# A change to a kernel

A Trainium2 kernel in Tile. Each change is traced through the code before it is run; then its result is given, and at the end why.

## The inputs

From the reference program:

~~~python
D_MODEL = 2048
BATCH = 1
SEQ = 256
DEPTH = 1
CHUNK = 64
EPS = 1e-6
PLE_DIM = 256
POOL_WINDOWS = (2, 4, 8, 16)
POOL_WIDTH = D_MODEL // 2
POOL_GROUP_DIM = POOL_WIDTH // len(POOL_WINDOWS)
SGU_BLOCK = 128
SGU_GROUPS = 8
SGU_WIDTH = D_MODEL // 2
SGU_GROUP_DIM = SGU_WIDTH // SGU_GROUPS
N_IN = POOL_WIDTH + 2 * SGU_WIDTH
N_EXPERT_GROUPS = 4
EXPERTS_PER_GROUP = 8
N_EXPERTS = N_EXPERT_GROUPS * EXPERTS_PER_GROUP
TOP_K_EXPERT = 2
D_EXPERT = D_MODEL // 4
MOE_BLOCK_ROWS = 256
kernel_name = "hybrid_pool_sgu_hmoe_block"
_drawn_inputs = setup_inputs
def setup_inputs(seed: int = 0) -> dict:
    key = jax.random.key(seed)
    ks = jax.random.split(key, 32)
    L, D = DEPTH, D_MODEL
    def nrm(k, shape, fan_in):
        return jax.random.normal(k, shape, jnp.float32) * (fan_in ** -0.5)
    def gain(k, shape):
        return 1.0 + 0.02 * jax.random.normal(k, shape, jnp.float32)
    def bias(k, shape, scale=0.02):
        return scale * jax.random.normal(k, shape, jnp.float32)
    return {
        "x": jax.random.normal(ks[0], (BATCH, SEQ, D), jnp.float32),
        "p": jax.random.normal(ks[1], (DEPTH, BATCH, SEQ, PLE_DIM), jnp.float32),
        "g_mix": gain(ks[2], (L, D)),
        "w_in": nrm(ks[3], (L, D, N_IN), D),
        "w_pool": nrm(ks[4], (L, len(POOL_WINDOWS), POOL_GROUP_DIM, POOL_GROUP_DIM), POOL_GROUP_DIM),
        "pool_scale": gain(ks[5], (L, POOL_WIDTH)),
        "w_branch_a": nrm(ks[6], (L, POOL_WIDTH, D), POOL_WIDTH),
        "sgu_ln_g": gain(ks[7], (L, SGU_WIDTH)),
        "sgu_ln_b": bias(ks[8], (L, SGU_WIDTH)),
        "w_spatial": nrm(ks[9], (L, SGU_GROUPS, SGU_BLOCK, SGU_BLOCK), SGU_BLOCK),
        "b_spatial": gain(ks[10], (L, SGU_GROUPS, SGU_BLOCK)),
        "w_branch_b": nrm(ks[11], (L, SGU_WIDTH, D), SGU_WIDTH),
        "w_merge_gate": nrm(ks[12], (L, D, 2 * D), D),
        "b_merge_gate": bias(ks[13], (L, 2 * D)),
        "w_out": nrm(ks[14], (L, D, D), D),
        "g_ffn": gain(ks[15], (L, D)),
        "w_router_group": nrm(ks[16], (L, D, N_EXPERT_GROUPS), D),
        "b_router_group": bias(ks[17], (L, N_EXPERT_GROUPS), 0.01),
        "w_router_expert": nrm(ks[18], (L, N_EXPERT_GROUPS, D, EXPERTS_PER_GROUP), D),
        "b_router_expert": bias(ks[19], (L, N_EXPERT_GROUPS, EXPERTS_PER_GROUP), 0.01),
        "w_exp_gate": nrm(ks[20], (L, N_EXPERTS, D, D_EXPERT), D),
        "w_exp_up": nrm(ks[21], (L, N_EXPERTS, D, D_EXPERT), D),
        "w_exp_down": nrm(ks[22], (L, N_EXPERTS, D_EXPERT, D), D_EXPERT),
        "g_ple": gain(ks[23], (L, D)),
        "w_ple_gate": nrm(ks[24], (L, D, D), D),
        "b_ple_gate": bias(ks[25], (L, D)),
        "w_ple_up": nrm(ks[26], (L, PLE_DIM, D), PLE_DIM),
        "g_final": gain(ks[27], (D,)),
    }
def setup_inputs(seed=0):
    import zlib
    import numpy as np
    out = dict(_drawn_inputs(seed))
    spreads = {}
    factors = {'pool_scale': 3.132,
     'sgu_ln_g': 7.834,
     'sgu_ln_b': 4.728,
     'b_spatial': 4.494,
     'b_merge_gate': 3.975,
     'g_ffn': 3.009,
     'b_router_group': 6.767,
     'b_router_expert': 4.432,
     'g_ple': 8.0,
     'b_ple_gate': 8.0,
     'g_final': 2.822}
    for name, (base, spread) in spreads.items():
        noise = np.random.default_rng([zlib.crc32(name.encode()), seed]).standard_normal(out[name].shape)
        drawn = base * np.exp(spread * noise) if base else spread * noise
        out[name] = __import__('jax').numpy.asarray(drawn.astype(out[name].dtype))
    for name, factor in factors.items():
        out[name] = (out[name] * factor).astype(out[name].dtype)
    return out
~~~

## The kernel

This version passes the check below. Parts that the changes do not touch are left out, as marked.

~~~python
from collections import deque
import concourse.bass as bass
import concourse.tile as tile
from concourse import mybir
from concourse.bass import ds
F32 = mybir.dt.float32
F32R = mybir.dt.float32r
I32 = mybir.dt.int32
BF16 = mybir.dt.bfloat16
AF = mybir.ActivationFunctionType
OP = mybir.AluOpType
AX = mybir.AxisListType.X
D = 2048
T = 256
EPS = 1e-6
# ... lines 16 to 31 stand in the diff
        self.free = deque()
        self.todo = deque()
        self.ready = deque()
        self.wanted = 0
        self.kept = deque()
        self.passing = []
        self.retiring = False
    def want(self, src, shape):
        self.todo.append((src, shape))
    def pump(self, parts=1):
        while self.free and self.todo:
# ... lines 43 to 53 left out
            self.ready.append((page, view))
    def add(self, *pages, parts=1):
        for page in pages:
            passing = any(page is q for q in self.passing)
            if passing and self.retiring:
                continue
            if self.wanted and not passing:
                self.wanted -= 1
                self.kept.append(page)
            else:
                self.free.append(page)
        self.pump(parts)
    def keep(self, n):
        self.wanted += n
    def claim(self):
        return self.kept.popleft()
    def take(self):
        return self.ready.popleft()
class Flow:
    def __init__(self, nc, pool, bg, bufs=4, look=3):
        self.nc, self.bg = nc, bg
        self.bufs, self.look = bufs, look
        self.hi = [pool.tile([128, 512], F32R, name=f"whi{i}") for i in range(bufs)]
        self.lo = [pool.tile([128, 512], F32R, name=f"wlo{i}") for i in range(bufs)]
        self.n = 0
        self.fifo = deque()
    def push(self, src, mm, after=None):
# ... lines 81 to 83 left out
        hi, lo = self.hi[i], self.lo[i]
        nc.scalar.activation(hi, src, AF.Copy)
        nc.vector.tensor_tensor(lo, src, hi.bitcast(F32), op=OP.subtract)
        self.fifo.append((hi, lo, mm, after))
        if self.bg:
            self.bg.popleft()()
        while len(self.fifo) > self.look:
            self.pop()
    def pop(self):
        hi, lo, mm, after = self.fifo.popleft()
        mm(hi, lo)
        if after:
            after()
    def flush(self):
        while self.fifo:
            self.pop()
def body(tc, x, p, g_mix, w_in, w_pool, pool_scale, w_branch_a, sgu_ln_g, sgu_ln_b, w_spatial,
         b_spatial, w_branch_b, w_merge_gate, b_merge_gate, w_out, g_ffn, w_router_group,
         b_router_group, w_router_expert, b_router_expert, w_exp_gate, w_exp_up, w_exp_down,
# ... lines 103 to 105 left out
    mm = nc.tensor.matmul
    V_, S_, P_ = nc.vector, nc.scalar, nc.gpsimd
# ... lines 108 to 111 left out
    psum = tc.alloc_tile_pool(name="psum", bufs=1, space=bass.MemoryType.PSUM)
    PS = [psum.tile([128, 512], F32, name=f"ps{i}") for i in range(8)]
    cst = tc.alloc_tile_pool(name="cst", bufs=1, side="left")
    base = tc.alloc_tile_pool(name="base", bufs=1, side="left")
    pages = [base.tile([128, 2048], F32, name=f"page{i}") for i in range(N_BASE)]
    X = pages[:2]
    pg_ws, pg_wp, pg_pm, pg_t = pages[2:6]
    st = Stream(nc)
    bg = deque()
    def ple_pages(q):
        c0, w = CHUNKS[q]
        wg = w_ple_gate[0, c0:c0 + w].rearrange("(k p) c -> p k c", p=128)
        cols = 1024 if w == 256 else 512
# ... lines 125 to 131 stand in the diff
            st.want(kp(wi, j, c0, 512), (4, 512))
    for c in range(4):
        for c0 in (0, 2048):
            for j in range(4):
                st.want(kp(wm, j, c0 + 512 * c, 512), (4, 512))
            if c == 0:
                st.want(bcast(b_merge_gate, D, c0).rearrange("p (a b) -> p a b", a=1), (1, D))
        for w in (w_branch_a, w_branch_b):
            for j in range(2):
                st.want(kp(w[0], j, 512 * c, 512), (4, 512))
    for c in range(4):
        for j in range(4):
            st.want(kp(w_out[0], j, 512 * c, 512), (4, 512))
    for P in range(NP):
        if P == PPLE:
            for c in range(2):
                st.want(kp(w_ple_up[0], 0, 1024 * c, 1024, 2), (2, 1024))
        for w in (w_exp_gate, w_exp_up):
# ... lines 150 to 169 stand in the diff
    flow = Flow(nc, spl, bg)
    wk = tc.alloc_tile_pool(name="wk", bufs=1, side="left", reuse_waits="tile")
    V = [wk.tile([128, 1024], F32, name=f"v{b}") for b in range(2)]
    A = [wk.tile([128, 1024], F32, name=f"a{b}") for b in range(2)]
    U = [wk.tile([128, 1024], F32, name=f"u{b}") for b in range(2)]
    lnb = wk.tile([128, 2, 1024], F32, name="lnb")
    rt = tc.alloc_tile_pool(name="rt", bufs=1, side="right", reuse_waits="tile")
    hT = [rt.tile([128, 512], F32R, name=f"hT{k}") for k in range(16)]
    zT = [rt.tile([128, 512], F32R, name=f"zT{k}") for k in range(8)]
    gT = [rt.tile([128, 512], F32R, name=f"gT{k}") for k in range(8)]
# ... lines 180 to 186 left out
    at = 0
    for name, v, n in (("gmix", g_mix[0], 16), ("pscale", pool_scale[0], 8), ("gffn", g_ffn[0], 16),
                       ("gple", g_ple[0], 16), ("bs", b_spatial[0], 8)):
        S_.dma_start(VR[at:at + n, :], v if name == "bs" else v.rearrange("(r c) -> r c", c=128))
        rows[name] = at
        at += n
    VT = cst.tile([128, at], F32, name="VT")
# ... lines 194 to 203 left out
    ident = cst.tile([128, 128], F32, name="ident")
    V_.tensor_scalar(ident, jp, 0.0, None, op0=OP.is_equal)
    tri = cst.tile([128, 128], BF16, name="tri")
    V_.tensor_scalar(tri, jp, 0.0, None, op0=OP.is_gt)
# ... lines 208 to 212 left out
    def keep_warm(n):
        for i in range(n):
            nc.tensor.transpose(PS[4][:, 0:128], ident, ident)
    keep_warm(WARM[0])
    nc.tensor.transpose(PS[7][:, 0:16], VR[0:16, :], ident[0:16, 0:16])
    V_.tensor_copy(VT[:, 0:16], PS[7][:, 0:16])
    keep_warm(WARM[1])
    def vectors():
        nc.tensor.transpose(PS[7][:, 0:at], VR[0:at, :], ident[0:at, 0:at])
        V_.tensor_copy(VT[:, 16:at], PS[7][:, 16:at])
    iot = cst.tile([128, 2, CAP], F32, name="iot")
    P_.iota(iot, pattern=[[WIN, 2], [1, CAP]], base=0, channel_multiplier=0, allow_small_or_imprecise_dtypes=True)
    pid = cst.tile([128, NP], F32, name="pid")
    for h in range(2):
        P_.iota(pid[h * 64:(h + 1) * 64, :], pattern=[[2 * WIN, NP]], base=h * WIN,
# ... lines 228 to 232 left out
    qoff = cst.tile([128, NP], F32, name="qoff")
    P_.iota(qoff, pattern=[[2 * WIN, NP]], base=0, channel_multiplier=0, allow_small_or_imprecise_dtypes=True)
    def inv_rms(ss, name, scale=1.0 / D, n=2):
        y = sm(name, [128, n])
        P_.tensor_scalar(y, ss, scale, EPS, op0=OP.mult, op1=OP.add)
        P_.tensor_tensor(y, y, mhalf[:, 0:n], op=OP.pow)
        return y
    def vmax(dst, src):
        V_.tensor_reduce(dst, src, axis=AX, op=OP.max)
    def vsum(dst, src):
        V_.tensor_reduce(dst, src, axis=AX, op=OP.add)
    def split_to(dst, src, scale=None):
        if scale is None:
            S_.activation(dst[:, 0:T], src, AF.Copy)
            V_.tensor_tensor(dst[:, T:], src, dst[:, 0:T].bitcast(F32), op=OP.subtract)
        else:
            S_.activation(dst[:, 0:T], src, AF.Copy, scale=scale)
            V_.scalar_tensor_tensor(dst[:, T:], src, scale, dst[:, 0:T].bitcast(F32),
                                    op0=OP.mult, op1=OP.subtract)
    def transposes(ps, src, c):
        for b in range(2):
            nc.tensor.transpose(ps[:, b * 128:b * 128 + 128], src[b][:, c * 128:c * 128 + 128], ident)
    misc_n = [0]
    def misc():
        misc_n[0] += 1
        return PS[6 + misc_n[0] % 2]
# ... lines 259 to 263 left out
    def unit(act, evac):
# ... lines 265 to 268 left out
        banks = PS[2 * i], PS[2 * i + 1]
# ... lines 270 to 315 left out
    def sumsq(b, c):
        cs = slice(c * 512, c * 512 + 512)
# ... lines 318 to 342 left out
    def evac_gelu(dst, c):
        def f(b, banks):
            S_.activation(dst[b][:, c * 512:(c + 1) * 512], banks[b], AF.Gelu_apprx_tanh, scale=r0[:, b:b + 1])
        return f
    def ln(b):
# ... lines 348 to 354 left out
        def norm():
            V_.tensor_scalar(V[b], V[b], mv[:, 0:1], small[f"rl{b}"][:, 0:1], op0=OP.subtract, op1=OP.mult)
        def aff(i, h):
            hs = slice(h * 512, h * 512 + 512)
            return lambda: V_.tensor_tensor(V[b][:, hs], V[b][:, hs], lnb[:, i, hs], op=(OP.mult, OP.add)[i])
        return [stats, norm] + [aff(i, h) for i in range(2) for h in range(2)]
    def ws_prep(q):
        def f():
            ps = misc()
            for g in range(4):
                nc.tensor.transpose(ps[:, g * 128:(g + 1) * 128], ws_raw[:, 4 * q + g, :], ident)
            S_.activation(wsT[:, 4 * q:4 * q + 4, :], ps.rearrange("p (g t) -> p g t", g=4), AF.Copy)
            V_.memset(wsT[64:128, 4 * q:4 * q + 4, 0:64], 0.0)
        return f
    two = lambda f, banks: [lambda b=b: f(b, banks) for b in range(2)]
    def skew(*chains, step=1):
        def at(t):
            return lambda: [c[t - i * step]() for i, c in enumerate(chains) if 0 <= t - i * step < len(c)]
        return [at(t) for t in range(max(i * step + len(c) for i, c in enumerate(chains)))]
    rest = lambda: None
    bg.extend([rest] * 8 + [vectors] + [rest] * 7)
    bg.append(lambda: V_.tensor_copy(pt[3], jp))
    bg.append(small_inputs)
    for c in range(4):
        for b in range(2):
            bg.append(lambda b=b, c=c: sumsq(b, c))
    bg.append(r0_done)
    for g in range(4):
        bg.extend(pool_matrix(g))
    unit(hT, lambda banks: two(evac_gelu(V, 0), banks))
    bg.extend([ws_prep(0), ws_prep(1)])
    unit(hT, lambda banks: two(evac_gelu(V, 1), banks) + ln(0) + ln(1))
    zr = [[pg_t[:, (2 * i + k) * T:(2 * i + k + 1) * T] for k in range(2)] for i in range(2)]
    def pool_group(g):
        z = zr[g % 2]
        def win(k):
            ps = []
            def f0():
                ps.append(misc()[:, 0:T])
                cs = slice(g * 256 + k * 128, g * 256 + k * 128 + 128)
                mm(ps[0], A[0][:, cs], pm[:, g, 0:2, :], start=True, stop=False, skip_group_check=True)
                mm(ps[0][:, 128:T], A[1][:, cs], pm[:, g, 2, :], start=False, stop=True, skip_group_check=True)
            return [f0, lambda: S_.activation(z[k], ps[0], AF.Copy)]
        def prod(m):
            ps = []
            def f0():
                ps.append(misc()[:, 0:T])
                for k in range(2):
                    mm(ps[0], wp[:, g, k, m * 128:m * 128 + 128], z[k], start=(k == 0), stop=(k == 1))
            return [f0, lambda: split_to(zT[2 * g + m], ps[0], vec("pscale", 2 * g + m))]
        return skew(win(0), win(1)) + skew(prod(0), prod(1))
    def evac_a(c):
        def f(b, banks):
            S_.activation(A[b][:, c * 512:(c + 1) * 512], banks[b], AF.Copy, scale=r0[:, b:b + 1])
        return lambda banks: two(f, banks) + pool_group(2 * c) + pool_group(2 * c + 1)
    for c in range(2):
        unit(hT, evac_a(c))
    def evac_u(c):
        bank = {}
        def prod(b):
            def f():
                ps = bank[b] = misc()
                for i in range(4):
                    g = 4 * c + i
                    mm(ps[:, i * 128:i * 128 + 128], wsT[:, g, :], V[b][:, g * 128:g * 128 + 128], start=True, stop=True)
            return f
        def gate(b, h):
            def f():
                for i in (2 * h, 2 * h + 1):
                    g = 4 * c + i
                    gs = slice(g * 128, g * 128 + 128)
                    V_.scalar_tensor_tensor(U[b][:, gs], bank[b][:, i * 128:i * 128 + 128], vec("bs", g), U[b][:, gs],
                                            op0=OP.add, op1=OP.mult)
            return f
        def tr(k):
            ps = []
            def f():
                ps.append(misc()[:, 0:T])
                transposes(ps[0], U, k)
            return [f, lambda: split_to(gT[k], ps[0])]
        return lambda banks: (two(evac_gelu(U, c), banks) + [prod(0), gate(0, 0), gate(0, 1), prod(1), gate(1, 0), gate(1, 1)]
                              + skew(*[tr(4 * c + i) for i in range(4)], step=2))
    for c in range(2):
        bg.extend([lambda c=c: load_wr(2 * c), lambda c=c: load_wr(2 * c + 1)])
        unit(hT, evac_u(c))
    bg.append(lambda: load_wr(4))
# ... lines 441 to 447 stand in the diff
        def f(b, banks):
            return [lambda: V_.scalar_tensor_tensor(SG[i][b], banks[b], r0[:, b:b + 1],
                                                    bias[i][:, c * 512:(c + 1) * 512], op0=OP.mult, op1=OP.add),
                    lambda: S_.activation(SG[i][b], SG[i][b], AF.Sigmoid)]
        return lambda banks: skew(f(0, banks), f(1, banks))
    def evac_y(c, i):
        def f(b, banks):
            V_.tensor_tensor(SG[i][b], SG[i][b], banks[b], op=OP.mult)
        def add(b):
            V_.tensor_tensor(SG[0][b], SG[0][b], SG[1][b], op=OP.add)
        def tr(k):
            ps = []
            def f():
                ps.append(misc()[:, 0:T])
                transposes(ps[0], SG[0], k)
            return [f, lambda: split_to(MT[4 * c + k], ps[0])]
        return lambda banks: two(f, banks) + ([] if not i else [lambda b=b: add(b) for b in range(2)]
                                              + [rest] + skew(*[tr(k) for k in range(4)], step=2))
    for c in range(4):
# ... lines 467 to 470 left out
        if c == 0:
            drain()
            wk.release()
            mg = tc.alloc_tile_pool(name="mg", bufs=1, side="left", reuse_waits="tile")
            MT.extend(mg.tile([128, 512], F32R, name=f"mT{k}") for k in range(16))
            st.add(pg_ws, pg_wp, pg_pm)
        if c == 1:
            bg.append(wr_gain)
        unit(zT, evac_y(c, 0))
        if c == 3:
            last_y = evac_y(c, 1)
            def end_y(banks):
                nonlocal rt, more
                todo = last_y(banks)
# ... lines 485 to 492 stand in the diff
        else:
            unit(gT, evac_y(c, 1))
    ss1 = sm("ss1", [128, 2, 4])
    lg = PS[7][:, 0:72].rearrange("p (b e) -> p b e", b=2)
    def evac_out(c):
        cs = slice(c * 512, (c + 1) * 512)
        def add(b, banks):
            return [lambda: V_.tensor_tensor(X[b][:, cs], X[b][:, cs], banks[b], op=OP.add),
                    lambda: S_.activation(banks[b], X[b][:, cs], AF.Square, accum_out=ss1[:, b, c:c + 1])]
        def lay(b):
            S_.activation(XP[b].rearrange("t (k p) -> t k p", k=16)[:, :, 32 * c:32 * c + 32],
                          X[b][:, cs].rearrange("t (p k) -> t k p", k=16), AF.Copy)
        def route(i):
            ps = PS[6]
            xr = pg_t[:, i * 512:(i + 1) * 512]
            def tr():
                for kk in range(2):
                    transposes(ps[:, kk * T:kk * T + T], X, 4 * c + 2 * i + kk)
            def copy():
                if i:
                    S_.activation(xr, ps, AF.Copy)
                else:
                    V_.tensor_copy(xr, ps)
            def logits():
                for kk in range(2):
                    k = 4 * c + 2 * i + kk
                    for b in range(2):
                        mm(lg[:, b, :], xr[:, kk * T + b * 128:kk * T + b * 128 + 128], wr[:, k, :],
                           start=(k == 0 and b == 0), stop=(k == 15), skip_group_check=True)
            return [tr, copy, rest, logits]
        def route_half(b):
            ps, xr = PS[6 * b], pg_t[:, b * 512:(b + 1) * 512]
            def tr():
                for kk in range(4):
                    nc.tensor.transpose(ps[:, kk * 128:kk * 128 + 128], X[b][:, (12 + kk) * 128:(13 + kk) * 128], ident)
            def copy():
                if b:
                    V_.tensor_copy(xr, ps)
                else:
                    S_.activation(xr, ps, AF.Copy)
            def logits():
                for kk in range(4):
                    mm(lg[:, b, :], xr[:, kk * 128:kk * 128 + 128], wr[:, 12 + kk, :], start=False, stop=(kk == 3),
                       skip_group_check=True)
            return [tr, copy, logits]
        if c == 3:
            def last(banks):
                (add0, sq0), (add1, sq1) = (add(b, banks) for b in range(2))
                (tr0, copy0, lg0), (tr1, copy1, lg1) = (route_half(b) for b in range(2))
                return [add0, tr0, sq0, copy0, add1, tr1, copy1, sq1, lg0, lg1] + [lambda b=b: lay(b) for b in range(2)]
            return last
        return lambda banks: skew(add(0, banks), add(1, banks)) + skew(route(0), route(1), step=3) + [lambda b=b: lay(b) for b in range(2)]
    for c in range(4):
        unit(MT, evac_out(c))
    flow.flush()
    drain()
# ... lines 549 to 561 stand in the diff
    r1 = inv_rms(ms1, "r1")
    L = sm("L", [128, 2, 36])
    for b in range(2):
        V_.scalar_tensor_tensor(L[:, b, :], lg[:, b, :], r1[:, b:b + 1], rb,
                                op0=OP.mult, op1=OP.add)
    dbg("x1", X)
# ... lines 568 to 576 left out
    def eq(o, x, y):
        V_.tensor_tensor(o, x, y, op=OP.is_equal)
    def times(o, x, y):
        V_.tensor_tensor(o, x, y, op=OP.mult)
# ... lines 581 to 590 left out
    V_.scalar_tensor_tensor(Le2, oh1, -1e30, Le, op0=OP.mult, op1=OP.add)
# ... lines 592 to 600 left out
    V_.tensor_tensor(O, O1, O2, op=OP.add)
    flat = lambda t: t.rearrange("p (b g) e -> p b (g e)", b=2)
    Ob = flat(O)
    rk = PS[6][:, 128:128 + 64].rearrange("p (b e) -> p b e", b=2)
    mm(rk[:, 0, :], tri, Ob[:, 0, :], start=True, stop=True)
    mm(rk[:, 1, :], ones, Ob[:, 0, :], start=True, stop=False)
    mm(rk[:, 1, :], tri, Ob[:, 1, :], start=False, stop=True)
# ... lines 608 to 615 left out
    SQ = sm("SQ", [128, 2, 2, NP])
    def late_routing():
        for i in range(2):
            for b in range(2):
                V_.tensor_scalar(SQ[:, i, b, :], qoff, -1.0, SW[:, i, b:b + 1], op0=OP.mult, op1=OP.add)
        shg = sm("shg", [128, 2, 4])
        V_.tensor_tensor(shg, L[:, :, 0:4], gm[:, :, None].to_broadcast([128, 2, 4]), op=OP.subtract)
# ... lines 623 to 625 left out
        for m, t, o in zip((m1, m2), ms, mt):
# ... lines 627 to 632 left out
        V_.tensor_tensor(de, mt[1], mt[0], op=OP.subtract)
        S_.activation(de, de, AF.Exp)
        w1 = sm("w1", [128, 2])
        V_.tensor_scalar(w1, de, 1.0, None, op0=OP.add)
        V_.reciprocal(w1, w1)
        V_.tensor_tensor(SW[:, 2, :], w1, pg, op=OP.mult)
        V_.tensor_tensor(SW[:, 3, :], SW[:, 2, :], de, op=OP.mult)
        ct = PS[2][:, 0:NE]
        mm(ct, ones, Ob[:, 0, :], start=True, stop=False)
        mm(ct, ones, Ob[:, 1, :], start=False, stop=True)
# ... lines 643 to 646 left out
        for i in range(4):
            for b in range(2):
                mm((C0, C1)[i % 2][:, (i // 2) * T + b * 128:(i // 2) * T + b * 128 + 128],
                   SW[:, i, b:b + 1].to_broadcast([128, 128]), ident, start=True, stop=True)
        for i in range(2):
            S_.activation(ROW[:, i::2, :], (C0, C1)[i].rearrange("p (a t) -> p a t", a=2), AF.Copy)
        return ci
    Y0, Y1, C0, C1, T0, T1 = PS[2:]
    iotf = iot.rearrange("p a b -> p (a b)")
    hpage, X2, pp = [], X, []
    def onehots(s):
        for b in range(2):
            V_.tensor_scalar(OHd[:, b, :], iotf, s(0, b), None, op0=OP.is_equal)
        for b in range(2):
            V_.scalar_tensor_tensor(OHd[:, b, :], iotf, s(1, b), OHd[:, b, :], op0=OP.is_equal, op1=OP.add)
        for b in range(2):
            V_.tensor_scalar(OHd[:, b, :], OHd[:, b, :], r1[:, b:b + 1], None, op0=OP.mult)
    def dispatch(xt, j):
        ps = (T0, T1)[j % 2].rearrange("p (k s) -> p k s", k=4)
        for kk in range(4):
            for b in range(2):
                mm(ps[:, kk, :], XP[b][:, (4 * j + kk) * 128:(4 * j + kk + 1) * 128], OHd[:, b, :],
                   start=(b == 0), stop=(b == 1), skip_group_check=True)
        V_.tensor_tensor(xt[j], ps, gfp[:, 4 * j:4 * j + 4, None].to_broadcast([128, 4, 2 * CAP]), op=OP.mult)
# ... lines 671 to 692 stand in the diff
               skip_group_check=True)
    def take2():
        a, b = st.take(), st.take()
        return (a[0], b[0]), (a[1], b[1])
    def overflow(ci, xt, ht, spare):
        xf = xt[0].rearrange("p k s -> p (k s)")
        rows_of = xf[:, 0:T]
        wt = [spare[:, i * 512:(i + 1) * 512] for i in range(4)]
        n = sm("ovs", [128, 2, 2])
        pw = sm("ovp", [128, 2])
        v = nc.values_load(ci[0:1, 0:1], min_val=0, max_val=T)
        with tc.If(v > CAP):
            for w in range(1, T // CAP):
                V_.tensor_scalar(n, SW[:, 0:2, :], float(-w * CAP), None, op0=OP.add)
                V_.tensor_scalar(pw[:, 0:1], pid[:, 0:1], float(w * CAP), None, op0=OP.add)
                with tc.For_i(0, NP, 1) as P:
# ... lines 709 to 711 left out
                    slot_weights(pw[:, 0:1], pw[:, 1:2])
                    for acc, wx in ((PS[0], w_exp_gate), (PS[1], w_exp_up)):
                        wv = wx[0].rearrange("(q i) (p k) c -> q i k p c", i=2, k=16)
                        for k in range(16):
                            ws = []
                            for i in range(2):
# ... lines 718 to 726 stand in the diff
                        for k in range(4):
                            ws = []
                            for i in range(2):
                                ws.append(wt[(2 * k + i) % 4])
                                nc.sync.dma_start(ws[i], wv[ds(P, 1), i, k, :, cs].rearrange("q p c -> (q p) c"))
                            down(Y0, ht, k, ws)
                        S_.activation(hid, Y0, AF.Copy)
                        for b in range(2):
                            mm((C0, C1)[b], rows_of[:, b * 128:b * 128 + 128], hid, start=True, stop=True)
                            V_.tensor_tensor(X2[b][:, cs], X2[b][:, cs], (C0, C1)[b], op=OP.add)
                    V_.tensor_scalar(n, n, float(-2 * WIN), None, op0=OP.add)
                    V_.tensor_scalar(pw[:, 0:1], pw[:, 0:1], float(2 * WIN), None, op0=OP.add)
    def p_up():
        pr = [hpage[-1][:, 1536 + b * T:1536 + (b + 1) * T] for b in range(2)]
        pT = hpage[-1][:, 1024:1536]
        for b in range(2):
            S_.dma_start(pr[b], p[0, 0, b * 128:(b + 1) * 128, :])
        for k in range(2):
            transposes(C1[:, k * T:(k + 1) * T], pr, k)
        V_.tensor_copy(pT, C1)
        for c in range(2):
            page, view = st.take()
            for h in range(2):
                for b in range(2):
                    for k in range(2):
                        mm((C0, C1)[b], pT[:, k * T + b * 128:k * T + b * 128 + 128],
                           view[:, k, h * 512:(h + 1) * 512], start=(k == 0), stop=(k == 1))
                    S_.activation(pp[b][:, c * 1024 + h * 512:c * 1024 + (h + 1) * 512], (C0, C1)[b], AF.Copy)
            st.add(page)
    onehots(lambda i, b: SW[:, i, b:b + 1])
    dispatch(xT[0], 0)
# ... lines 758 to 766 stand in the diff
            p_up()
        if P == NP - 1:
# ... lines 769 to 774 stand in the diff
                pgs, views = take2()
                for kk in range(4):
                    gate_up(acc, xt, 4 * j + kk, [w[:, kk, :] for w in views])
# ... lines 778 to 783 stand in the diff
                    ci = late_routing()
                if P == 0 and i and not j:
                    xpage.append(st.claim())
                    xT.append([xpage[1][:, q * 512:(q + 1) * 512].rearrange("p (k s) -> p k s", k=4)
                               for q in range(4)])
                if P < NP - 1 and i:
# ... lines 790 to 801 stand in the diff
            late = None
            overflow(ci, xt, hT_of(7), st.kept[0])
# ... lines 804 to 826 stand in the diff
    def sumsq2(q, b):
        c0, w = CHUNKS[q]
        S_.activation((C0, C1)[b][:, 0:w], X2[b][:, c0:c0 + w], AF.Square, accum_out=ss2[:, b, q:q + 1])
    def gx_of(q):
        c0, w = CHUNKS[q]
        for k in range(w // 128):
            ps = (T0, T1)[k // 2][:, k % 2 * T:(k % 2 + 1) * T]
            transposes(ps, X2, c0 // 128 + k)
            split_to(gx[k], ps, vec("gple", c0 // 128 + k))
    def ple(banks, kk, nk, hi, lo, b):
        ah, al = gx[kk][:, b * 128:b * 128 + 128], gx[kk][:, T + b * 128:T + b * 128 + 128]
        mm(banks[b], ah, hi, start=(kk == 0), stop=False, skip_group_check=True)
        mm(banks[b], ah, lo, start=False, stop=False, skip_group_check=True)
        mm(banks[b], al, hi, start=False, stop=(kk == nk - 1), skip_group_check=True)
    def ple_part(q, n):
        ns = slice(n * 512, (n + 1) * 512)
        for b in range(2):
            if q == 0:
                S_.activation(ACC[b][:, ns], PS[b], AF.Copy)
            else:
                V_.tensor_tensor(ACC[b][:, ns], ACC[b][:, ns], PS[b], op=OP.add)
    gate_page = [None, None, 0]
    def ple_push(q, j):
        nk = CHUNKS[q][1] // 128
        n, kk = j // nk, j % nk
        if not gate_page[2]:
            gate_page[0:2] = st.take()
            gate_page[2] = nk * gate_page[1].shape[2] // 512
        at = n * 512 % gate_page[1].shape[2]
        flow.push(gate_page[1][:, kk, at:at + 512],
                  lambda hi, lo: [ple(PS[0:2], kk, nk, hi, lo, b) for b in range(2)],
                  (lambda: ple_part(q, n)) if kk == nk - 1 else None)
        gate_page[2] -= 1
        if not gate_page[2]:
# ... lines 861 to 886 stand in the diff
                for b in range(2):
# ... lines 888 to 908 stand in the diff
    ms2, r2 = sm("ms2", [128, 2]), sm("r2", [128, 2])
    ms3, r3 = sm("ms3", [128, 2]), sm("r3", [128, 2])
    def inv(b, ss, ms, r):
        vsum(ms[:, b:b + 1], ss[:, b, :])
        P_.tensor_scalar(r[:, b:b + 1], ms[:, b:b + 1], 1.0 / D, EPS, op0=OP.mult, op1=OP.add)
        P_.tensor_tensor(r[:, b:b + 1], r[:, b:b + 1], mhalf[:, 0:1], op=OP.pow)
    cb = CHUNKS[LAST][0] // 128
    def gx_half(b):
        for kk in range(2):
            ps, g = (T0, T1)[b][:, kk * 128:kk * 128 + 128], vec("gple", cb + kk)
            h, l = gx[kk][:, b * 128:b * 128 + 128], gx[kk][:, T + b * 128:T + b * 128 + 128]
            S_.activation(h, ps, AF.Copy, scale=g)
            V_.scalar_tensor_tensor(l, ps, g, h.bitcast(F32), op0=OP.mult, op1=OP.subtract)
    def begin(b, n):
        ns = slice(n * 512, (n + 1) * 512)
        t = ACC[b][:, ns]
        if b == 0 and n < 2:
            V_.scalar_tensor_tensor(t, t, r2[:, b:b + 1], bc[0][:, ns], op0=OP.mult, op1=OP.add)
        else:
            S_.activation(t, t, AF.Copy, scale=r2[:, b:b + 1])
            P_.tensor_tensor(t, t, bc[0][:, ns], op=OP.add)
    def ends(b, n):
        ns = slice(n * 512, (n + 1) * 512)
        t, o, ps = ACC[b][:, ns], X2[b][:, ns], PS[4 * b + n]
        r = r2[:, b:b + 1]
        mul = P_ if b and n < 2 else V_
        return [lambda: V_.scalar_tensor_tensor(t, ps, r, t, op0=OP.mult, op1=OP.add),
                lambda: S_.activation(t, t, AF.Sigmoid),
                lambda: mul.tensor_tensor(t, t, pp[b][:, ns], op=OP.mult),
                lambda: V_.tensor_tensor(o, o, t, op=OP.add),
                lambda: S_.activation(t, o, AF.Square, accum_out=ss3[:, b, n:n + 1])]
    def scaled(b, n):
        ns = slice(n * 512, (n + 1) * 512)
        o = X2[b][:, ns]
        V_.scalar_tensor_tensor(o, o, r3[:, b:b + 1], bc[1][:, ns], op0=OP.mult, op1=OP.mult)
        nc.sync.dma_start(out[0, b * 128:(b + 1) * 128, ns], o)
    for b in range(2):
        add_rows(LAST, b)
        for kk in range(2):
            nc.tensor.transpose((T0, T1)[b][:, kk * 128:kk * 128 + 128], X2[b][:, (cb + kk) * 128:(cb + kk + 1) * 128],
                                ident)
    gx_half(0)
    sumsq2(LAST, 0)
    inv(0, ss2, ms2, r2)
    gx_half(1)
    sumsq2(LAST, 1)
# ... lines 955 to 959 left out
    for b in range(2):
        for n in range(4):
            for kk in range(2):
                ple([PS[n], PS[4 + n]], kk, 2, *parts[2 * n + kk], b)
            todo.append(ends(b, n))
# ... lines 965 to 979 left out
    ex.release()
    base.release()
    cst.release()
    fin.release()
    more.release()
    psum.release()
_INS = ['x', 'p', 'g_mix', 'w_in', 'w_pool', 'pool_scale', 'w_branch_a', 'sgu_ln_g', 'sgu_ln_b', 'w_spatial',
        'b_spatial', 'w_branch_b', 'w_merge_gate', 'b_merge_gate', 'w_out', 'g_ffn', 'w_router_group',
        'b_router_group', 'w_router_expert', 'b_router_expert', 'w_exp_gate', 'w_exp_up', 'w_exp_down',
        'g_ple', 'w_ple_gate', 'b_ple_gate', 'w_ple_up', 'g_final']
_OUTS = [((1, 256, 2048), 'float32')]
def kernel(**inputs):
# ... lines 992 to 998 stand in the diff
        arrays[f"in_{name}_dram"] = a
        args.append(nc.dram_tensor(f"in_{name}_dram", a.shape, mybir.dt.from_np(a.dtype), kind="ExternalInput").ap())
    for i, (shape, dtype) in enumerate(_OUTS):
        args.append(nc.dram_tensor(f"out_{i}_dram", shape, mybir.dt.from_np(_np.dtype(dtype)),
                                   kind="ExternalOutput").ap())
    with tile.TileContext(nc) as tc:
# ... lines 1005 to 1008 left out
~~~

## The check

Each version is built for the chip and then run in the instruction-level simulator with its race detector on. The run must end, and the outputs must be finite and agree with the reference within bounds. A version can fail by a data race, a semaphore race, a deadlock, NaN or inf, wrong values, a read of memory that it has not written, or a refusal by the build. The simulator fills memory that was never written with NaN and refuses most reads of bytes that still belong to an earlier tile. Tile gives a tile its slot at its first write; tiles of one tag take their slots in the order in which the code first writes them, while other ready work may be reordered; a deadlock over slots is found when the kernel is built.

## Change 1, to the kernel above

~~~diff
--- before.py
+++ after.py
@@ -16,16 +16,18 @@
 NG, NE = 4, 32
 CAP = 64
 WIN = 256
-N_BASE = 11
+N_BASE = 12
 NP = NE // 2
+FULL = 8
+NL = NP - FULL
 PPLE = 9
 WARM = 12, 12
 ROUTE_WARM = 38, 20
-KEEP = {(0, 0, 2): 2, (3, 0, 2): 1, (5, 0, 2): 1, (8, 0, 2): 2, (11, 0, 2): 1}
+KEEP = {(0, 0, 2): 1, (5, 0, 2): 1, (8, 0, 2): 2, (11, 0, 2): 1}
 CHUNKS = ((0, 512), (512, 512), (1024, 384), (1408, 384), (1792, 256))
 LAST = len(CHUNKS) - 1
-LAST_AT = (8, 10)
-LAST_SPLIT = {9: (0,), 10: (1,), 12: (2, 4), 13: (5, 6), 14: (7, 3)}
+LAST_AT = (4, 5)
+LAST_SPLIT = {4: (0,), 5: (1, 2), 6: (4, 5), 7: (6, 7, 3)}
 class Stream:
     def __init__(self, nc):
         self.nc = nc
@@ -125,7 +127,7 @@
         return [(wg[:, :, c:c + cols], (w // 128, cols)) for c in range(0, D, cols)]
     def push_at(q):
         n = CHUNKS[q - 1][1] // 32
-        return [2 + j * 10 // n for j in range(n)] if q == LAST else [j * NP // n for j in range(n)]
+        return [1 + j * 5 // n for j in range(n)] if q == LAST else [j * NL // n for j in range(n)]
     wi, wm = w_in[0], w_merge_gate[0]
     for c0 in (2048, 2560, 0, 512, 1024, 1536):
         for j in range(4):
@@ -150,20 +152,24 @@
             for j in range(4):
                 for e in (2 * P, 2 * P + 1):
                     st.want(w[0, e].rearrange("(p k) c -> p k c", k=16)[:, 4 * j:4 * j + 4, :], (4, 512))
+                if w is w_exp_gate and j == 1 and 0 < P <= FULL:
+                    for k in range(4):
+                        for e in (2 * P - 2, 2 * P - 1):
+                            st.want(w_exp_down[0, e].rearrange("(p k) c -> p k c", k=4)[:, k:k + 1, :], (1, D))
     for q, (c0, w) in enumerate(CHUNKS):
         gate = ple_pages(q - 1) if q else []
         at = push_at(q)[::CHUNKS[q - 1][1] // 32 // len(gate)] if q else []
-        for P in range(NP):
+        for P in range(FULL, NP):
             if w > 256:
                 for e in (2 * P, 2 * P + 1):
                     st.want(w_exp_down[0, e].rearrange("(p k) c -> p k c", k=4)[:, :, c0:c0 + w], (4, w))
             else:
                 st.want(w_exp_down[0, 2 * P:2 * P + 2].rearrange("e (p k) c -> p e k c", k=4)[:, :, :, c0:c0 + w],
                         (2, 4, w))
-            if P in at:
-                st.want(*gate[at.index(P)])
-            if q == LAST and P in LAST_AT:
-                st.want(*ple_pages(q)[LAST_AT.index(P)])
+            if P - FULL in at:
+                st.want(*gate[at.index(P - FULL)])
+            if q == LAST and P - FULL in LAST_AT:
+                st.want(*ple_pages(q)[LAST_AT.index(P - FULL)])
     for v in (b_ple_gate, g_final):
         st.want(bcast(v, D).rearrange("p (a b) -> p a b", a=1), (1, D))
     spl = tc.alloc_tile_pool(name="spl", bufs=1, side="left", reuse_waits="tile")
@@ -441,7 +447,7 @@
     wr_gain = lambda: V_.tensor_tensor(wr, wr, VT[:, rows["gffn"]:rows["gffn"] + 16, None].to_broadcast([128, 16, 36]),
                                        op=OP.mult)
     more = None
-    MT, XP = [], []
+    MT, XP, yh, yl, hTe, oce = [], [], [], [], [], []
     SG = [[pg_t[:, (2 * i + b) * 512:(2 * i + b + 1) * 512] for b in range(2)] for i in range(2)]
     bias = [None, None]
     def evac_gate(c, i):
@@ -485,8 +491,12 @@
                 rt.release()
                 more = tc.alloc_tile_pool(name="more", bufs=1, side="right", reuse_waits="tile")
                 rt = tc.alloc_tile_pool(name="rt2", bufs=1, side="right", reuse_waits="tile")
-                st.passing = [rt.tile([128, 2048], F32, name=f"pageR{i}") for i in range(6)]
+                st.passing = [rt.tile([128, 2048], F32, name=f"pageR{i}") for i in range(5)]
                 XP.extend(more.tile([128, 2048], F32, name=f"pageM{i}") for i in range(2))
+                yh.extend(more.tile([128, 512], F32R, name=f"yh{i}") for i in range(2))
+                yl.extend(more.tile([128, 512], F32R, name=f"yl{i}") for i in range(2))
+                hTe.extend(more.tile([128, 4, 128], F32, name=f"hTe{i}") for i in range(2))
+                oce.extend(more.tile([128, T], F32R, name=f"oce{i}") for i in range(2))
                 st.add(*bias, *st.passing)
                 return todo
             unit(gT, end_y)
@@ -549,13 +559,13 @@
     mg.release()
     spl.release()
     ex = tc.alloc_tile_pool(name="ex", bufs=1, side="left", reuse_waits="tile")
-    xpage = [ex.tile([128, 2048], F32, name=f"pageT{i}") for i in range(2)]
-    xT = [[t[:, j * 512:(j + 1) * 512].rearrange("p (k s) -> p k s", k=4) for j in range(4)] for t in xpage[:1]]
+    xpage = [ex.tile([128, 2048], F32, name="pageT")]
+    xT = [[t[:, j * 512:(j + 1) * 512].rearrange("p (k s) -> p k s", k=4) for j in range(4)] for t in xpage]
     hid = ex.tile([128, 512], F32, name="hid")
     OHd = ex.tile([128, 2, 2 * CAP], F32, name="OHd")
     ROW = ex.tile([128, 4, T], F32, name="ROW")
     wsl = ex.tile([128, NP], F32, name="wsl")
-    st.add(*[ex.tile([128, 2048], F32, name=f"pageX{i}") for i in range(3)], xpage.pop(), pg_t)
+    st.add(*[ex.tile([128, 2048], F32, name=f"pageX{i}") for i in range(4)], pg_t)
     rw = [hid[:, i * 64:(i + 1) * 64].rearrange("p (a e) -> p a e", a=8) for i in range(6)]
     ms1 = sm("ms1", [128, 2])
     vsum(ms1, ss1)
@@ -671,22 +681,56 @@
     def slot_weights(pidc, dst):
         V_.scalar_tensor_tensor(hid.rearrange("p (a t) -> p a t", a=2), ROW[:, 0:2, :], pidc, ROW[:, 2:4, :],
                                 op0=OP.is_equal, op1=OP.mult, accum_out=dst)
-    def slot_rows(pidc, dst, t):
-        V_.tensor_scalar(t, ROW[:, 0, :], pidc, None, op0=OP.is_equal)
-        V_.scalar_tensor_tensor(dst, ROW[:, 1, :], pidc, t, op0=OP.is_equal, op1=OP.add)
+    def slot_rows(pidc, dst):
+        V_.tensor_scalar(dst, ROW[:, 0, :], pidc, None, op0=OP.is_equal)
+        V_.scalar_tensor_tensor(dst, ROW[:, 1, :], pidc, dst.bitcast(F32), op0=OP.is_equal, op1=OP.add)
     def gate_up(acc, xt, k, ws):
         for i in range(2):
             mm(acc[i * 64:i * 64 + 64, :], xt[k // 4][:, k % 4, i * CAP:(i + 1) * CAP], ws[i],
                start=(k == 0), stop=(k == 15), skip_group_check=True)
-    def hidden(acc, weight):
-        S_.activation(hid, acc[0], AF.Silu)
-        V_.scalar_tensor_tensor(hid, hid, weight, acc[1], op0=OP.mult, op1=OP.mult)
+    hid_k = hid.rearrange("s (k p) -> s p k", k=4)
+    def hidden_gate(acc):
+        S_.activation(hid_k, acc.rearrange("s (p k) -> s p k", k=4), AF.Silu)
+    def hidden_up(acc, weight):
+        V_.scalar_tensor_tensor(hid_k, hid_k, weight, acc.rearrange("s (p k) -> s p k", k=4), op0=OP.mult, op1=OP.mult)
     def hidden_t(dst):
         for k in range(4):
-            nc.tensor.transpose(C0[:, k * 128:k * 128 + 128], hid.rearrange("s (p k) -> s k p", k=4)[:, k, :], ident)
+            nc.tensor.transpose(C0[:, k * 128:k * 128 + 128], hid[:, k * 128:k * 128 + 128], ident)
         S_.activation(dst, C0.rearrange("p (k s) -> p k s", k=4), AF.Copy)
     def hT_of(P):
-        return hpage[P // 4][:, P % 4 * 512:(P % 4 + 1) * 512].rearrange("p (k s) -> p k s", k=4)
+        if P < FULL:
+            return hTe[P % 2]
+        at = (P - FULL) % 4 * 512
+        return hpage[(P - FULL) // 4][:, at:at + 512].rearrange("p (k s) -> p k s", k=4)
+    def split_y(i, y, w):
+        S_.activation(yh[i][:, 0:w], y[:, 0:w], AF.Copy)
+        V_.tensor_tensor(yl[i][:, 0:w], y[:, 0:w], yh[i][:, 0:w].bitcast(F32), op=OP.subtract)
+    YE = PS[2:6]
+    def down_early(P):
+        ht = hT_of(P)
+        for k in range(4):
+            pgs, views = take2()
+            for c in range(4):
+                for i in range(2):
+                    mm(YE[c][i * 64:i * 64 + 64, :], ht[:, k, i * 64:i * 64 + 64], views[i][:, 0, c * 512:(c + 1) * 512],
+                       start=(k == 0), stop=(k == 3), skip_group_check=True)
+            st.add(*pgs)
+        slot_rows(pid[:, P:P + 1], oce[P % 2])
+        for c in range(2):
+            split_y(c, YE[c], 512)
+    def combine_early(P, h):
+        for c in (2 * h, 2 * h + 1):
+            banks = YE[0:2] if c % 2 else (T0, T1)
+            for b in range(2):
+                for y in (yh, yl):
+                    mm(banks[b], oce[P % 2][:, b * 128:b * 128 + 128], y[c % 2], start=(y is yh), stop=(y is yl),
+                       skip_group_check=True)
+            for b in range(2):
+                cs = slice(c * 512, (c + 1) * 512)
+                V_.tensor_tensor(X2[b][:, cs], X2[b][:, cs], banks[b], op=OP.add)
+        if not h:
+            for c in range(2, 4):
+                split_y(c % 2, YE[c], 512)
     def down(y, ht, k, ws):
         for i in range(2):
             mm(y[i * 64:i * 64 + 64, :], ht[:, k, i * 64:i * 64 + 64], ws[i], start=(k == 0), stop=(k == 3),
@@ -718,9 +762,10 @@
                                 ws.append(wt[(2 * k + i) % 4])
                                 nc.sync.dma_start(ws[i], wv[ds(P, 1), i, k].rearrange("q p c -> (q p) c"))
                             gate_up(acc, xt, k, ws)
-                    hidden(PS[0:2], pw[:, 1:2])
+                    hidden_gate(PS[0])
+                    hidden_up(PS[1], pw[:, 1:2])
                     hidden_t(ht)
-                    slot_rows(pw[:, 0:1], rows_of, xf[:, T:2 * T])
+                    slot_rows(pw[:, 0:1], rows_of)
                     wv = w_exp_down[0].rearrange("(q i) (p k) c -> q i k p c", i=2, k=4)
                     for c in range(4):
                         cs = slice(c * 512, (c + 1) * 512)
@@ -758,9 +803,9 @@
     dispatch(xT[0], 1)
     sq = lambda P: (lambda i, b: SQ[:, i, b, P:P + 1])
     late = None
+    accs = PS[0:2]
     for P in range(NP):
-        accs = PS[2 * (P % 2):2 * (P % 2) + 2]
-        if P in (4, 8, 12):
+        if P in (FULL, FULL + 4):
             hpage.append(st.claim())
         if P == PPLE:
             pp = [st.claim() for b in range(2)]
@@ -769,6 +814,7 @@
             st.retiring = True
             st.add(xpage[0])
         xt = xT[P % 2]
+        early = 0 < P <= FULL
         for i, acc in enumerate(accs):
             for j in range(4):
                 st.keep(KEEP.get((P, i, j), 0))
@@ -778,6 +824,11 @@
                 st.add(*pgs)
                 if not i and not j and late:
                     late()
+                if not i and early:
+                    if j == 1:
+                        down_early(P - 1)
+                    elif j > 1:
+                        combine_early(P - 1, j - 2)
                 if P == 0 and not i and j < 2:
                     dispatch(xt, j + 2)
                 if P == 0 and not i and j == 2:
@@ -790,12 +841,10 @@
                     if j == 0:
                         onehots(sq(P + 1))
                     dispatch(xT[(P + 1) % 2], j)
-            if not i and P:
+            if not i:
                 slot_weights(pid[:, P:P + 1], wsl[:, P:P + 1])
-        if P == 0:
-            slot_weights(pid[:, P:P + 1], wsl[:, P:P + 1])
-            hpage.append(st.claim())
-        hidden(accs, wsl[:, P:P + 1])
+                hidden_gate(acc)
+        hidden_up(acc, wsl[:, P:P + 1])
         late = lambda P=P: hidden_t(hT_of(P))
         if P == 6:
             late()
@@ -804,23 +853,20 @@
     late()
     rt.release()
     fin = tc.alloc_tile_pool(name="fin", bufs=1, side="right", reuse_waits="tile")
-    oc2 = [fin.tile([128, 2 * T], F32R, name=f"oc{i}") for i in range(NP // 2)]
-    oc = [oc2[P // 2][:, P % 2 * T:(P % 2 + 1) * T] for P in range(NP)]
-    yh, yl = ([fin.tile([128, 512], F32R, name=f"{n}{i}") for i in range(2)] for n in ("yh", "yl"))
+    oc2 = [fin.tile([128, 2 * T], F32R, name=f"oc{i}") for i in range(NL // 2)]
+    oc = {P: oc2[(P - FULL) // 2][:, P % 2 * T:(P % 2 + 1) * T] for P in range(FULL, NP)}
+    lx = [fin.tile([128, 512], F32R, name=f"lx{i}") for i in range(4)]
     flow = Flow(nc, fin, bg, look=2)
     gx = [fin.tile([128, 512], F32R, name=f"gx{k}") for k in range(4)]
     st.add(xpage[1])
     S_.activation(wsl[:, 0:1], wsl[:, 0:1], AF.Sigmoid)
     ACC = XP
     ss2, ss3 = sm("ss2", [128, 2, 5]), sm("ss3", [128, 2, 4])
-    def split_y(i, w):
-        S_.activation(yh[i][:, 0:w], (Y0, Y1)[i][:, 0:w], AF.Copy)
-        V_.tensor_tensor(yl[i][:, 0:w], (Y0, Y1)[i][:, 0:w], yh[i][:, 0:w].bitcast(F32), op=OP.subtract)
     def combine(P, w):
         for b in range(2):
             for y in (yh, yl):
                 mm((C0, C1)[b][:, 0:w], oc[P][:, b * 128:b * 128 + 128], y[P % 2][:, 0:w],
-                   start=(P == 0 and y is yh), stop=(P == NP - 1 and y is yl), skip_group_check=True)
+                   start=(P == FULL and y is yh), stop=(P == NP - 1 and y is yl), skip_group_check=True)
     def add_rows(q, b):
         c0, w = CHUNKS[q]
         V_.tensor_tensor(X2[b][:, c0:c0 + w], X2[b][:, c0:c0 + w], (C0, C1)[b][:, 0:w], op=OP.add)
@@ -861,26 +907,26 @@
             st.add(gate_page[0])
     last_pages, parts = [], {}
     def last_split(t):
-        hi, lo = ([(oc2[0], oc2[1]), (oc2[2], oc2[3]), (oc2[4], oc2[5]), (gx[3], oc2[6])]
-                  + list(zip(flow.hi, flow.lo)))[t]
+        hi, lo = ([(lx[0], lx[1]), (lx[2], lx[3]), (oc2[0], oc2[1]), (gx[3], gx[2])] + list(zip(flow.hi, flow.lo)))[t]
         n, kk = t // 2, t % 2
         src = last_pages[n // 2][:, kk, n % 2 * 512:n % 2 * 512 + 512]
         S_.activation(hi, src, AF.Copy)
         V_.tensor_tensor(lo, src, hi.bitcast(F32), op=OP.subtract)
         parts[t] = hi, lo
     for q, (c0, w) in enumerate(CHUNKS):
-        for P in range(NP):
+        for P in range(FULL, NP):
             if w > 256:
                 pgs, views = take2()
             else:
                 page, view = st.take()
                 pgs, views = (page,), (view[:, 0], view[:, 1])
+            y = (Y0, Y1)[P % 2]
             for k in range(4):
-                down((Y0, Y1)[P % 2][:, 0:w], hT_of(P), k, [v[:, k, :] for v in views])
+                down(y[:, 0:w], hT_of(P), k, [v[:, k, :] for v in views])
             st.add(*pgs)
             if q == 0:
-                slot_rows(pid[:, P:P + 1], oc[P], OHd.rearrange("p b s -> p (b s)"))
-            if P:
+                slot_rows(pid[:, P:P + 1], oc[P])
+            if P > FULL:
                 combine(P - 1, w)
             elif q:
                 combine(NP - 1, CHUNKS[q - 1][1])
@@ -888,21 +934,22 @@
                     add_rows(q - 1, b)
                 for b in range(2):
                     sumsq2(q - 1, b)
-            split_y(P % 2, w)
+            split_y(P % 2, y, w)
+            s = P - FULL
             if q:
                 for j, at in enumerate(push_at(q)):
-                    if at == P:
+                    if at == s:
                         ple_push(q - 1, j)
-                if P == 1:
+                if s == (0 if q == LAST else 1):
                     if q == LAST:
                         flow.flush()
                     gx_of(q - 1)
             if q == LAST:
-                if P in LAST_AT:
+                if s in LAST_AT:
                     last_pages.append(st.take()[1])
-                if P == 12:
+                if s == 6:
                     flow.flush()
-                for t in LAST_SPLIT.get(P, ()):
+                for t in LAST_SPLIT.get(s, ()):
                     last_split(t)
     combine(NP - 1, CHUNKS[LAST][1])
     bc = [st.take()[0] for i in range(2)]
@@ -992,7 +1039,7 @@
     import numpy as _np
     import concourse.bacc as _bacc
     from concourse.bass_utils import run_bass_kernel_spmd as _run
-    nc = _bacc.Bacc("TRN2", target_bir_lowering=False, num_devices=1)
+    nc = _bacc.Bacc("TRN2", target_bir_lowering=False, num_devices=1, dynamic_dma_scratch_size=1024)
     arrays, args = {}, []
     for name in _INS:
         a = _np.ascontiguousarray(inputs[name])
~~~

### Trace

1. Hunks in order.
- Constants: `N_BASE` 12, `FULL` 8, `NL` 8, new `KEEP`, `LAST_AT`, `LAST_SPLIT`.
- `push_at`: spreads the pushes over `NL` steps, or gives 1..5 for the last chunk.
- Stream order: whole-row down pages for pairs 0..7 sit between gate pages; chunked down pages cover pairs 8..15 only.
- Pools: five `pageR`; `yh`, `yl`, `hTe`, `oce` in `more`; one `pageT`, four `pageX`.
- Helpers: `slot_rows` in place; `hidden` split in two; `down_early` and `combine_early` on PS[2:6] and T0, T1.
- Loop: `accs` fixed to PS[0:2]; early work at j = 1, 2, 3.
- Tail: `oc` for eight pairs, new `lx`, loops from `FULL`, `gx_of` at `s == (0 if q == LAST else 1)`.
- Entry: `dynamic_dma_scratch_size=1024`.

2. Do the stream's wants and takes agree? For P=1 the wants are gate j0 (2 pages), gate j1 (2), eight pages (k outer, e inner), gate j2, j3, then up. The takes are `take2()` at j=0, `take2()` at j=1, then `down_early(0)` with four `take2()`, then the rest. P=8 does the same for pair 7; P=9 has no early part on either side. The view (1, 2048) serves `views[i][:, 0, c * 512:(c + 1) * 512]`. The orders match.

3. Are kept pages enough? `KEEP` sums to 5: one for `xpage[1]`, one each for the claims at P=8 and P=12, two for `pp`. For P=0, six pages are added between the keep at j=2 and the claim at i=1, j=0; five pages can be passing, so at least one is kept. The page kept at P=5 is `st.kept[0]` at P=6 and is claimed at P=8. Stream pages are 6+3+1+4+5 = 19, less 5 kept = 14, at most the 16 that P=15 consumes, so no `pageR` holds tail data when retiring begins. Nothing runs dry here.

4. Is the hidden layout right? `hid_k` puts column 4p+k at k*128+p. `hidden_t` transposes `hid[:, k * 128:k * 128 + 128]`, so partition p of block k holds row 4p+k, which is the row of `w_exp_down` in "(p k) c -> p k c". `slot_weights` overwrites `hid` before `hidden_gate`; the earlier pair's `late()` ran at j=0, and for P=0 `late_routing` wrote `ROW` at j=2. The operands of `hidden_up` are one SBUF and one PSUM tensor, within the PSUM page's one-PSUM-input rule in the Trainium skill.

5. Do the early PSUM banks clash? `hidden_t` uses PS[4] at j=0 and its copy precedes `down_early` in code. `down_early` fills PS[2..5] and splits PS[2], PS[3] into y[0], y[1]. `combine_early(P, 0)` puts c=0 in T0, T1 and c=1 in PS[2], PS[3], both already split; then PS[4], PS[5] are split. h=1 repeats with c=2, 3. Expert accumulators stay in PS[0:2]. The two 64-row halves lie in different quadrants, so their `start` clears do not meet. Conflicting accesses within these tiles are ordered by their declared operands.

6. Does the in-place `slot_rows` hold? The first write fills `dst`, the second reads `dst.bitcast(F32)` at the same elements and writes F32R. Both writes carry the F32R type for `oce`; in `overflow`, `rows_of` is plain F32. Values are 0, 1 or their sum. Closed.

7. Does `overflow` at P=6 harm live data? `hT_of(7)` is `hTe[1]`; pair 5 in it was consumed by `down_early(5)` at P=6, and pair 6 is in `hTe[0]`. X2 is X, but dispatch reads `XP`, so early additions do not feed later experts.

8. Is `p_up` at P=9 safe? `hpage[-1]` is the page claimed at P=8; columns 1024..2047 belong to pairs 10 and 11, not yet written. Safe.

9. Tail stream positions. For q=1, n=16, `push_at` gives 0,0,1,1,...,7,7; every fourth gives [0,2,4,6], four unique steps for four pages. For LAST, n=12, it gives 1,1,1,2,2,3,3,3,4,4,5,5; every third gives [1,2,3,4]. At s=4 the gate page precedes the first last page on both sides. Takes match wants.

10. Now, is `gx` written before `flow` uses it? `flow = Flow(nc, fin, bg, look=2)`. `push` ends with `while len(self.fifo) > self.look: self.pop()`, and `pop` runs `mm(hi, lo)`, which is `ple`, reading `gx[kk]`. The only earlier writer is `gx_of`, through `split_to(gx[k], ...)`. Formerly for q=1 one push came per P: P=0 j=0, P=1 j=1, fifo length 2, no pop, then `gx_of` at P=1.

11. By hand now, q=1. s=0 (P=8): pushes j=0 and j=1; length 2, no pop; the test s == 1 fails, so no `gx_of`. s=1 (P=9): the push loop comes first; j=2 makes length 3 > 2, so j=0 is popped. Its kk is 0, so `ple` issues `mm(banks[b], ah, hi, ...)` with `ah` from `gx[0]`. Then j=3 pops j=1, reading `gx[1]`. Only after that loop does `if s == (0 if q == LAST else 1)` call `gx_of(0)`. Lines 81 to 83 of `push` are not shown, but the printed append and loop already determine the pops.

12. Could an earlier write fill `gx`? It is created from `fin` just after `rt.release()`; the lines between only use `st.add`, a sigmoid on `wsl`, and small tiles. The q=0 pass has no push and no `gx_of`; `last_split` touches `gx` only in the last chunk. So the matmul reads a tile with no prior write, over bytes that belonged to the `rt2` pages. The schedule may not move a later write ahead of a code-earlier read.

13. Middle and last trips. q=2: the leftover two of q=1 are popped at s=0, then j=0 and j=1 of q=2 are popped at s=1 with the old chunk's `gx`. q=3 has j=2 at s=1, which pops j=0 likewise. q=LAST flushes and runs `gx_of` at s=0 with pushes from s=1, which is right. So later chunks would also give wrong products.

14. Remaining places. `last_split` t=2 uses `oc2[0]`, `oc2[1]` at s=5, after pairs 8..11 were combined; t=3 uses `gx[3]`, `gx[2]` after the flush at s=6. `combine` starts at P == FULL and stops at 15. The full space total cannot be formed.

15. Weighing: the early path closes throughout. The tail pops two projections before `gx` has any data, on every schedule, so the forecast is a read of unwritten memory, caught at the build or in the simulator. NaN and wrong sums would only come after it.

Verdict before the run: it reads memory that it has not written, or goes out of bounds (chance of passing: 4 in 100).

### Result

The version read memory that it had not written, or went out of bounds.

~~~text
RuntimeError: Attempt to read data for sbuf tensor gx0_7422 (id: 171) accessed memory that's potentially conflicting with
  - pageR4_3027 (line 494, 
~~~

## Trying a fix

Steps 10 to 12 found this. The message's gx0 is `gx[0]`, read by the matmul popped at q=1, s=1; pageR4 (line 494) is the `rt2` page previously on those bytes. The message is cut after that line. Calling `gx_of` before that step's pushes also mends step 13's chunks.

~~~diff
--- before.py
+++ after.py
@@ -938,11 +938,11 @@
             s = P - FULL
             if q:
-                for j, at in enumerate(push_at(q)):
-                    if at == s:
-                        ple_push(q - 1, j)
                 if s == (0 if q == LAST else 1):
                     if q == LAST:
                         flow.flush()
                     gx_of(q - 1)
+                for j, at in enumerate(push_at(q)):
+                    if at == s:
+                        ple_push(q - 1, j)
             if q == LAST:
                 if s in LAST_AT:
~~~

At s=0 the two pushes of q=2 and q=3 pop exactly the two products left from the previous chunk, so `gx_of` at s=1 overwrites nothing still needed and precedes the first new pop. The last chunk has no push at s=0, so it is unchanged. Tiles, pages and stream order stay the same. A race or wrong value later in the tail, hidden until now, is the remaining risk. Chance of passing: 85 in 100.

The patched version passed the check.

The pass confirms that `gx_of(q - 1)` before the step's pushes is enough in the simulator; the patched version was not run on a chip. The patch cures the fault and keeps the whole change. It gives up only the place of the s=1 pushes ahead of the `gx_of` work. Another place, untried: for every chunk, `flow.flush()` and `gx_of` at s=0 before its pushes, losing the carry of two products between chunks.

## Why change 1 failed

Deciding rule, from the check's terms: a version can fail by a read of memory that it has not written, and the simulator refuses most reads of bytes that still belong to an earlier tile. The same push-then-`gx_of` order stood in the passing kernel, protected by one push per step for q=1: after P=1 the fifo held only two. By the code a chip would be harmed too (not run): stale page data enters the products.

The trace in hindsight. Steps 10 to 13 decided it, and they hold: step 11 gives the order, step 12 the former owner of the bytes. Recounted: two unready pops in q=1, two wrong in q=2, one in q=3, none in the last chunk. Step 11 left lines 81 to 83 of `push` unseen, and step 14 left the space total open. The patched version keeps the early path of steps 2 to 8 and passed the check, which settles the space total and leaves no second fault that the check shows.

To carry over. When a loop that feeds a look-ahead fifo is shortened so that more pushes fall in each step, recount the fifo length at each step that fills or refills the buffer the popped work reads. Check that each fill comes after the last pop that needs the old contents and before the first pop that needs the new ones.
